# A change to a kernel

A Trainium2 kernel in Tile. Each change is traced through the code before it is run; then its result is given, and at the end why.

## The inputs

From the reference program:

~~~python
D_MODEL = 1024
BATCH = 1
SEQ = 1024
DEPTH = 2
N_MIXERS = 2
N_MLSTM_LAYERS = (DEPTH + 1) // 2
N_CONV_LAYERS = DEPTH // 2
MLSTM_INNER = 2 * D_MODEL
MLSTM_HEADS = 4
MLSTM_HEAD_DIM = MLSTM_INNER // MLSTM_HEADS
QKV_BLOCK = 4
MLSTM_CONV = 4
CHUNK = 64
CONF_KERNEL = 31
D_FF = 2816
FFN_CONV = 3
EPS = 1e-6
kernel_name = "hybrid_mlstm_conformer_convffn_adaln"
_first_inputs = setup_inputs
_narrow_inputs = setup_inputs
~~~

The reference program's inputs, by name, type and shape:

~~~text
x: float32 [1, 1024, 1024]
c: float32 [1, 1024]
ada_w: float32 [2, 1024, 6144]
ada_b: float32 [2, 6144]
norm_mix_g: float32 [2, 1024]
norm_ffn_g: float32 [2, 1024]
final_g: float32 [1024]
mlstm_w_up: float32 [1, 1024, 4096]
mlstm_conv_w: float32 [1, 4, 2048]
mlstm_conv_b: float32 [1, 2048]
mlstm_wq: float32 [1, 512, 4, 4]
mlstm_wk: float32 [1, 512, 4, 4]
mlstm_wv: float32 [1, 512, 4, 4]
mlstm_w_if: float32 [1, 6144, 8]
mlstm_b_if: float32 [1, 8]
mlstm_ln_w: float32 [1, 2048]
mlstm_skip: float32 [1, 2048]
mlstm_w_down: float32 [1, 2048, 1024]
conf_w_pw1: float32 [1, 1024, 2048]
conf_b_pw1: float32 [1, 2048]
conf_dw_w: float32 [1, 31, 1024]
conf_dw_b: float32 [1, 1024]
conf_ln_g: float32 [1, 1024]
conf_ln_b: float32 [1, 1024]
conf_w_pw2: float32 [1, 1024, 1024]
conf_b_pw2: float32 [1, 1024]
ffn_w_up: float32 [2, 1024, 5632]
ffn_conv_w: float32 [2, 3, 5632]
ffn_conv_b: float32 [2, 5632]
ffn_w_down: float32 [2, 2816, 1024]
~~~

## The kernel

This version passes the check below. Parts that the changes do not touch are left out, as marked.

~~~python
from contextlib import ExitStack
from itertools import chain
import concourse.bass as bass
import concourse.tile as tile
from concourse import mybir
from concourse._compat import with_exitstack
F32 = mybir.dt.float32
F32R = mybir.dt.float32r
AF = mybir.ActivationFunctionType
ALU = mybir.AluOpType
PSUM = bass.MemoryType.PSUM
DRAM = bass.MemoryType.DRAM
P = 128
D = 1024
S = 1024
DEPTH = 2
KB = D // P
HS = 512
NHALF = S // HS
INNER = 2048
IB = INNER // P
HEADS = 4
CB = IB // HEADS
DH = INNER // HEADS
NJ = S // P
# ... lines 26 to 31 left out
LINE = 64
BIG = 1.0e30
GUARD_MAX = 1.0e17
PAR = {}
_n = 0
for _name, _w in (
# ... lines 38 to 42 left out
    ("mcb", IB),
    ("lnw", IB),
    ("skip", IB),
    ("fcw", DEPTH * FK * 2 * FB),
    ("fcb", DEPTH * 2 * FB),
# ... lines 48 to 54 left out
    ("wq", IB * 4),
    ("wv", IB * 4),
# ... lines 57 to 65 left out
NCON = _n
# ... lines 67 to 72 left out
def trunk(ctx, tc, a):
    nc = tc.nc
    v, sc, gp, pe = nc.vector, nc.scalar, nc.gpsimd, nc.tensor
    dma = nc.sync.dma_start
    main = ctx.enter_context(tc.tile_pool(name="main", bufs=1))
    hpool = ctx.enter_context(tc.tile_pool(name="hpool", bufs=16))
    wpool = ctx.enter_context(tc.tile_pool(name="wpool", bufs=3))
    tpool = ctx.enter_context(tc.tile_pool(name="tpool", bufs=4))
    psum = ctx.enter_context(tc.tile_pool(name="psum", bufs=8, space=PSUM))
    dpool = ctx.enter_context(tc.tile_pool(name="dpool", bufs=1, space=DRAM))
    def phase(name, bufs=1, side=None):
        return tc.tile_pool(name=name, bufs=bufs, side=side, reuse_waits="tile")
    uid = [0]
    def nm(s):
        uid[0] += 1
        return f"{s}_{uid[0]}"
    def ps(shape=(P, HS)):
        return psum.tile(list(shape), F32, tag="ps", name=nm("ps"), padded_shape=[P, HS])
# ... lines 91 to 97 stand in the diff
        dims = {
            "ada_b": (DEPTH, 48),
            "gmix": (DEPTH, KB),
            "gffn": (DEPTH, KB),
            "mcw": (MK, IB),
            "fcw": (DEPTH, FK, 2 * FB),
            "fcb": (DEPTH, 2 * FB),
# ... lines 105 to 112 left out
        return par[:, o + i : o + i + left]
    ones = main.tile([P, P], F32, name="ones")
    gp.memset(ones, 1.0)
# ... lines 116 to 118 left out
    def open_x(side):
        x_es[0] = ExitStack()
        pool = x_es[0].enter_context(phase(nm("xpool"), side=side))
        x_[0] = pool.tile([P, KB, S], F32, name=nm("x"))
        acc_[0] = pool.tile([P, HS], F32, name=nm("acc"))
    def close_x():
        x_es[0].close()
    mod = main.tile([P, DEPTH, 48], F32, name="mod")
    sclA = main.tile([P, DEPTH, 2, KB], F32, name="sclA")
    ada_ = []
    def raw_tile(pool=wpool, bufs=3):
        return pool.tile([P, 1024], F32, tag="raw", name=nm("raw"), bufs=bufs)
    def ada_product(layer, b):
        crep, take = ada_
        w = take()
        dma(w, a["ada"][layer, b])
        v.scalar_tensor_tensor(w, w, 1.0, crep, ALU.mult, ALU.mult, accum_out=mod[:, layer, b : b + 1])
    def ada_bias(layer, b0, b1):
        o, _ = PAR["ada_b"]
        o += 48 * layer
        m = mod[:, layer, b0:b1]
        v.tensor_tensor(m, m, par[:, o + b0 : o + b1], ALU.add)
    def ada_block(layer, b):
        ada_product(layer, b)
        ada_bias(layer, b, b + 1)
# ... lines 144 to 156 stand in the diff
        v.scalar_tensor_tensor(
            sclA[:, layer, which, k0:k1], mod[:, layer, b + k0 : b + k1], 1.0, g[:, k0:k1], ALU.add, ALU.mult
        )
    def split(raw, out_hi, out_lo, engine=None):
        sc.copy(out_hi, raw)
        (engine or v).tensor_tensor(out_lo, raw, out_hi.bitcast(F32), ALU.subtract)
    def double(pool=wpool, tag="wu", bufs=3):
        return pool.tile([P, 2, 2 * HS], F32R, tag=tag, name=nm(tag), bufs=bufs)
    def load_weight(src, tag="wu", pool=wpool, bufs=3, ahead=30, engine=None, take=None):
        with tc.high_priority(ahead):
# ... lines 167 to 175 left out
            for i in range(2):
                t = take()
                split(r[:, i * n : i * n + n], t[:, 0, :n], t[:, 1, :n], engine)
                w.append(t)
            return w, n // P
    PASS = ((0, 0), (0, 1), (1, 0))
    def proj_k(o, w, acts, k, nk):
        tiles, n = w
        t, c = tiles[k // n], k % n * P
# ... lines 185 to 197 left out
    def inverse_rms(total):
        r = t512()[:, : total.shape[-1]]
        sc.activation(r, total, AF.Sqrt, scale=1.0 / D, bias=epst)
# ... lines 201 to 204 left out
    def htile():
        return operand(hpool)
    HALVES = ((0, HS), (HS, S))
    LAST = ((0, HS), (HS, HS + HS // 2), (HS + HS // 2, S))
    class Norm:
        PARTS = HALVES
        def __init__(self, x, layer, which):
            self.x, self.layer, self.which = x, layer, which
            self.acts = [[], []]
            self.r = [None] * len(self.PARTS)
            self.squared = [0] * len(self.PARTS)
        def affine(self, k):
            layer, which = self.layer, self.which
            b = 24 * which + k
            return sclA[:, layer, which, k : k + 1], mod[:, layer, b : b + 1]
        def square(self, h, k):
            c0, c1 = self.PARTS[h]
            xs = self.x[:, k, c0:c1]
            acc = acc_[0][:, : c1 - c0]
            if k == 0:
                sc.activation(acc, xs, AF.Square)
            else:
                s = t512()[:, : c1 - c0]
                sc.activation(s, xs, AF.Square)
                v.tensor_tensor(acc, acc, s, ALU.add)
            self.squared[h] += 1
        def stats(self, h):
            if self.r[h] is None:
# ... lines 233 to 236 left out
                pe.matmul(o, ones, acc_[0][:, : c1 - c0], start=True, stop=True)
                self.r[h] = inverse_rms(o)
        def apply(self, h, k):
# ... lines 240 to 242 left out
            t = t512()
            v.scalar_tensor_tensor(t, self.x[:, k, h * HS : (h + 1) * HS], A, self.r[h], ALU.mult, ALU.mult)
            hl = htile()
            sc.activation(hl[:, 0], t, AF.Identity, bias=sh)
            v.scalar_tensor_tensor(hl[:, 1], t, sh, hl[:, 0].bitcast(F32), ALU.add, ALU.subtract)
            self.acts[h].append(hl)
    class FfnNorm(Norm):
        def __init__(self, layer):
            super().__init__(x_[0], layer, 1)
            self.spill = dpool.tile([P, KB, S], F32, name=nm("x_d"))
        def plain(self, h, k):
            A, sh = self.affine(k)
            xs = self.x[:, k, h * HS : (h + 1) * HS]
            v.scalar_tensor_tensor(xs, xs, A, self.r[h], ALU.mult, ALU.mult)
            sc.activation(xs, xs, AF.Identity, bias=sh)
            return xs
        def square(self, h, k):
            sl = slice(h * HS, (h + 1) * HS)
            dma(self.spill[:, k, sl], self.x[:, k, sl])
            super().square(h, k)
        def apply(self, h, k):
            xs = self.plain(h, k)
            hl = htile()
# ... lines 266 to 287 stand in the diff
            hl = htile()
            sc.activation(hl[:, 0], xs, AF.Identity, scale=A, bias=sh)
            sc.activation(xs, xs, AF.Identity, scale=A, bias=sh)
            v.tensor_tensor(hl[:, 1], xs, hl[:, 0].bitcast(F32), ALU.subtract)
            self.acts[h].append(hl)
    class FinalNorm(Norm):
        PARTS = LAST
        def __init__(self):
            super().__init__(x_[0], 0, 0)
        def square(self, h, k):
            super().square(h, k)
# ... lines 299 to 301 left out
        def apply(self, h, k):
            c0, c1 = self.PARTS[h]
            xs = self.x[:, k, c0:c1]
            v.tensor_tensor(xs, xs, self.r[h], ALU.mult)
# ... lines 306 to 308 left out
    def follow(make):
        def step(h, m):
            if (h, m) == (0, 0):
                norms.append(make())
# ... lines 313 to 327 left out
    class Ready:
        def __init__(self, make, then):
            self.acts = [[], []]
            self.make, self.then = make, then
# ... lines 332 to 336 left out
    class Weights:
        def __init__(self, srcs):
            self.srcs = list(srcs)
            self.tiles = []
        def load(self, n, **kw):
            while len(self.tiles) < min(n, len(self.srcs)):
                self.tiles.append(load_weight(self.srcs[len(self.tiles)], **kw))
# ... lines 344 to 347 left out
    def up_stream(ws, src, n, lead=3, both=False):
# ... lines 349 to 409 left out
    class Forms:
        LATE = ("s1", "raw1", "raw0")
        def __init__(self, g, val, one, engine=None):
            self.src, self.one, self.engine = (g, val), one, engine
            self.raw = [None, None]
            self.s1_ = None
            self.summed = False
        def load(self, i):
            if self.raw[i] is None:
                self.raw[i] = raw_tile()
                dma(self.raw[i], self.src[i])
            return self.raw[i][:, :HS], self.raw[i][:, HS:]
# ... lines 422 to 431 left out
        def early(self, keep=True):
# ... lines 433 to 451 left out
        def late(self, *what):
# ... lines 453 to 466 left out
    class Seven:
        def __init__(self, forms, right, n):
            self.forms, self.right, self.n = forms, right, n
            self.banks = [None] * 7
            self.done = set()
            self.part = None
# ... lines 473 to 509 left out
    class Operands:
        FORMS = ("b11", "b21", "t1", "t3", "b22", "t2", "t4")
        def __init__(self, p_d, t_d, hx):
            self.p_d, self.t_d, self.hx = p_d, t_d, hx
            self.kept = None
            self.free, self.places, self.right = [], [{}], [None]
        def sums(self, j, g, spare):
            h0, h1 = slice(0, HS), slice(HS, S)
            if j % 2 == 0:
                self.kept = t1, b12 = t512(), t512()
# ... lines 520 to 529 left out
        def take(self):
            pool = self.free.pop(0)
            return operand(pool), pool
        def add(self, n=-1):
            self.places.append({name: [] for name in self.FORMS})
            self.right.append({name: [] for name in self.FORMS})
        def release(self, name):
            self.free += self.places[-2].pop(name)
            right = self.right[-1]
            while len(self.free) >= len(self.FORMS) and len(right["t4"]) < CHUNK // 2:
                self.forms(CHUNK * (len(self.right) - 2) + 2 * len(right["t4"]))
        def forms(self, j):
            b11, b2, t13, t42 = t512(), raw_tile(), self.extra[0](), self.extra[1]()
# ... lines 543 to 545 left out
            dma(t42, self.t_d[j // 2][:, 1])
            halves = lambda t: (t[:, :HS], t[:, HS:])
            (b21, b22), (t1, t3), (t4, t2) = halves(b2), halves(t13), halves(t42)
            for name, src in zip(self.FORMS, (b11, b21, t1, t3, b22, t2, t4)):
                t, place = self.take()
                split(src, t[:, 0], t[:, 1])
# ... lines 552 to 557 stand in the diff
        p_d = [dpool.tile([P, S], F32, name=nm("p_d")) for _ in range(FB)]
        with ExitStack() as es_h:
            hx = es_h.enter_context(phase(nm("hx"), 3 * HALF, side=side))
            t_d = [dpool.tile([P, 2, S], F32, name=nm("t_d")) for _ in range(CHUNK)]
            ops = Operands(p_d, t_d, hx)
            with ExitStack() as es_u:
                ux = es_u.enter_context(phase(nm("ux"), side=side))
                down = ffn_up(layer, normed, p_d, hx, ux, es_u, other, ops)
            open_x(other)
            for k in range(KB):
                dma(x_[0][:, k, :], normed.spill[:, k, :])
            ffn_down(layer, down, p_d, ops, following, other)
    def ffn_up(layer, normed, p_d, hx, ux, es_u, other, ops):
        pairs = {}
        def pair(j, one):
            pairs[j] = Forms(a["fup"][layer, j], a["fup"][layer, FB + j], one)
            pairs[j].early(j >= LEAD)
        LEAD = 3
        for j in range(LEAD):
            pair(j, lambda: operand(hx))
        right = {"b11": normed.acts[0][:HALF], "b21": normed.acts[0][HALF:]}
        seven = [Seven(pairs[j], right, HALF) for j in range(LEAD)]
        u = {}
        def channel(b, pool=ux):
            t = pool.tile([P, S + LINE], F32, tag="u", name=nm("u"), bufs=2 + (pool is ux))
            u[b] = t[:, : FK - 1 + S]
# ... lines 584 to 586 left out
        def evacuate(j, s, q):
# ... lines 588 to 595 left out
            def ready(name, at):
# ... lines 597 to 599 left out
                if name in ("c11", "c12") and {"c11", "c12"} <= s.ready:
                    s.gate = conv(j)
                    sc.activation(s.gate, s.gate, AF.Silu)
# ... lines 603 to 625 left out
        x = normed.x
        at = lambda k, h: x[:, k, h * HS : (h + 1) * HS]
        for name in ("t1", "t3", "b22", "t2", "t4"):
            right[name] = []
        def form(name, src, take):
            t = take()
            split(src, t[:, 0], t[:, 1])
            right[name].append(t)
# ... lines 634 to 638 left out
        low, high = range(HALF), range(HALF, KB)
        for k in low:
            normed.plain(1, k)
# ... lines 642 to 645 left out
        for j in (1, 2):
            pairs[j].first()
            pairs[j].form("s1", pairs[j].s1_)
            if j == 1:
                pairs[0].late("raw1")
        for j in range(LEAD):
            both_of(j, 2)
        for k in high:
            normed.plain(1, k)
        for k in low:
            sub(at(k, 1), at(HALF + k, 1), at(k, 1))
        for k in low:
            form("t3", at(k, 1), near)
        pairs[0].late("raw0")
        pairs[1].late("raw1")
# ... lines 661 to 664 left out
        for k in low:
            sub(at(HALF + k, 1), at(HALF + k, 1), at(k, 0))
        for k in high:
            form("t2", at(k, 1), far)
        for k in high:
            sub(at(k, 0), at(k, 0), at(k, 1))
        for k in high:
            form("t4", at(k, 0), far)
# ... lines 673 to 679 stand in the diff
        def conv(b):
            taps = [pv("fcw", layer, t, b) for t in range(FK)]
            c = rx.tile([P, S], F32, tag="c", name=nm("c"), bufs=2)
            sc.activation(c, body(b), AF.Identity, scale=taps[FK - 1], bias=pv("fcb", layer, b))
            for i in range(FK - 2, -1, -1):
                v.scalar_tensor_tensor(c, u[b][:, i : i + S], taps[i], c, ALU.mult, ALU.add)
            return c
        pairs[1].one = pairs[2].one = more
        pairs[1].late("s2")
        for j, q in ((0, 5), (0, 4), (0, 6), (1, 4), (1, 6), (1, 5), (2, 3), (2, 6), (2, 4), (2, 5)):
            both_of(j, q)
            if (j, q) == (0, 6):
                pairs[2].late("raw1")
            elif (j, q) == (1, 4):
                pairs[1].late("s4")
                pairs[2].late("raw0")
            elif (j, q) == (1, 5):
                pair(LEAD, more)
                pairs[LEAD].load(1)
            elif (j, q) == (2, 6):
                pairs[LEAD].late("s1", "raw1")
        for name in ops.FORMS:
            ops.places[0][name] = [hx if name in ("b22", "t2", "t4") else hpool] * HALF
        ops.add()
        down = None
        for j in range(LEAD, FB):
# ... lines 706 to 715 stand in the diff
                    s.forms.late("raw0")
                evacuate(j, s, q)
                if j + 1 < FB:
                    if q == 1:
                        pair(j + 1, more)
                        pairs[j + 1].load(1)
                    elif q == 6:
                        pairs[j + 1].late("s1", "raw1")
                else:
                    ops.release(PRODUCTS[q][1])
                    if q == 1:
                        down = down_forms(layer, 0, 0, single(wpool, "raw", 3))
                    elif q == 6:
                        down.late("s1", "raw1")
                    elif q == 5:
                        down.late("raw0")
        return down
    def down_forms(layer, c, m, one):
        f = Forms(a["fdownS"][layer, c, m], a["fdownS"][layer, c, m + 1], one)
        f.early()
        f.load(1)
        return f
    def ffn_down(layer, forms, p_d, ops, following, other):
        x = x_[0]
        gate = lambda m: mod[:, layer, 40 + m : 41 + m]
        with phase(nm("dx"), side=other) as dx:
# ... lines 742 to 744 left out
            def last(h):
# ... lines 746 to 750 left out
                acts[h].append(t)
            ws = Weights([a["fdownP"][layer, m] for m in range(KB)])
            place = lambda: ops.take()[0]
            lead = 3
            for c in range(2):
                right = ops.right[-1]
                if c == 0:
                    ops.add()
                s = Seven(forms, right, CHUNK // 2)
# ... lines 760 to 772 left out
                for m in range(0, KB, 2):
# ... lines 774 to 776 left out
                    for n, q in enumerate(ORDER if m else (0, 1, 2, 3, 6, 4, 5)):
# ... lines 778 to 781 left out
                        if m == KB - 2:
                            if c == 0:
                                ops.release(PRODUCTS[q][1])
                            else:
                                ops.free += ops.places[-1].pop(PRODUCTS[q][1])
                        if (m + 2, c) != (KB, 1):
                            if q == 1:
                                forms = down_forms(layer, c + (m + 2) // KB, (m + 2) % KB, one)
                            elif q == 6:
                                forms.late("s1", "raw1")
                            elif q == 5 and m == KB - 2:
                                forms.late("raw0")
                        elif q in (1, 6, 5):
                            ws.load(1 + (1, 6, 5).index(q))
# ... lines 796 to 800 left out
                        if q == 0:
                            k1 = t512()
                            sc.copy(k1, o[0])
# ... lines 804 to 807 left out
                        elif q == 2:
                            k5 = t512()
                            sc.copy(k5, o[2])
                        elif q == 4:
                            v.tensor_tensor(k1, k1, o[4], ALU.add)
                            v.tensor_tensor(k5, k5, k1, ALU.add)
                            residual(k5, gate(m + 1), m + 1, HS)
                            residual(k1, gate(m), m, HS)
                            residual(k1, gate(m + 1), m + 1, 0)
# ... lines 817 to 822 left out
            os = [ps() for _ in range(lead)]
            for k in range(REST):
                for i in range(lead):
                    proj_k(os[i], ws.tiles[i], acts[0], k, REST)
            for h, (c0, c1) in enumerate(LAST if layer == DEPTH - 1 else HALVES):
                for m in range(KB):
                    ws.load(m + 3, take=place)
                    w = ws.tiles[m]
                    at = c0 % HS
                    o = os[m] if not h and m < lead else proj(w, [t[:, :, at : at + c1 - c0] for t in acts[c0 // HS]])
                    residual(o, gate(m), m, c0)
# ... lines 834 to 840 stand in the diff
        v_d = [dpool.tile([NJ, P, DH], F32, name=f"v_d{h}") for h in range(HEADS)]
        rows_d = dpool.tile([2, HEADS, S], F32, name="rows_d")
        if True:
            m4 = keep.tile([P, 2, IB, 4], F32, name="m4")
            biases = keep.tile([P, HEADS, NJ, NJ], F32, name="biases")
            vmean = keep.tile([P, HEADS, NJ], F32, name="vmean")
# ... lines 847 to 853 stand in the diff
                gp.memset(g.bitcast(F32), 0.0)
            grow = k1.tile([16, S], F32, name="grow")
            gtok = k1.tile([P, NJ, 8], F32, name="gtok")
# ... lines 857 to 865 stand in the diff
                wkx = wxt[:, : IB * 16].rearrange("p (j i o) -> p j i o", j=IB, i=4)
                wif = [
                    wxt[:, IB * 16 + n * IB * 32 : IB * 16 + (n + 1) * IB * 32].rearrange(
                        "p (j g o) -> p j g o", j=IB, g=8
                    )
                    for n in range(3)
                ]
                wq = pv("wq").rearrange("p (j o) -> p j o", j=IB)
                wv = pv("wv").rearrange("p (j o) -> p j o", j=IB)
                def fold(out, wsmall, wide, n):
                    b = wsmall.rearrange("p j (u o) -> p j u o", u=1).broadcast_to([P, IB, n, 4])
                    v.tensor_tensor(wide, wide, b, ALU.mult)
                    v.tensor_reduce(out, wide, mybir.AxisListType.X, ALU.add)
                wk4 = mp.tile([P, IB, 4], F32, name="wk4", bufs=1)
                dma(wk4, a["wk"])
                g1 = mp.tile([P, IB, 8], F32, name="g1", bufs=1)
                g1k = mp.tile([P, IB, 8], F32, name="g1k", bufs=1)
                mm = mp.tile([P, IB, 4], F32, name="mm", bufs=1)
# ... lines 884 to 889 left out
                v.tensor_scalar(mm, mm, float(DH) ** -0.5, None, ALU.mult)
                m4r = mp.tile([P, 2, IB, 4], F32R, name="m4r", bufs=1)
# ... lines 892 to 894 left out
            ada_[1] = ada_tiles(k1, 2)
            es_x0.close()
            T1_AT, T1_ENG = IB - 2, v
            with ExitStack() as es_z:
                es_u = ExitStack()
                mp = es_u.enter_context(phase("m1", 2))
                def post(j, u, xc, xr):
                    gs = gst[j % 2]
                    gp.tensor_copy(gs[:, 0:8], g1r[:, 0, j, :].bitcast(F32))
                    gp.tensor_copy(gs[:, 8:16], g1r[:, 1, j, :].bitcast(F32))
                    for h in range(NHALF):
                        sl = slice(h * HS, (h + 1) * HS)
                        og = ps()
                        pe.matmul(og, gs, xr[h][:, 0], start=True, stop=False)
                        pe.matmul(og, gs, xr[h][:, 1], start=False, stop=True)
                        if j == 0:
                            v.tensor_copy(grow[:, sl], og[:16, :])
                        else:
                            v.tensor_tensor(grow[:, sl], og[:16, :], grow[:, sl], ALU.add)
                    bv = mp.tile([P, 160], F32, tag="bv", name=nm("bv"))[:, :137]
                    gp.tensor_tensor(
                        bv[:, 0:128].rearrange("p (n o) -> p n o", o=4),
                        wv[:, j : j + 1, :].broadcast_to([P, 32, 4]),
                        mask4.rearrange("p (n u) -> p n u", u=1).broadcast_to([P, 32, 4]),
                        ALU.mult,
                    )
                    gp.tensor_copy(bv[:, 128:137], g2[:, j, :])
                    vt = mp.tile([P, NJ, P], F32, tag="vt", name=nm("vt"))
                    hd, jj = divmod(j, CB)
                    for J0 in range(0, NJ, 3):
                        n = min(3, NJ - J0)
                        ov = ps()
                        for q in range(n):
                            t0 = MK - 1 + (J0 + q) * P
                            pe.matmul(
                                ov[:, q * 137 : (q + 1) * 137], u[:, t0 : t0 + P], bv, start=True, stop=True
                            )
                        o3 = ov[:, : n * 137].rearrange("p (q c) -> p q c", c=137)
                        sc.copy(vt[:, J0 : J0 + n, :], o3[:, :, 0:128])
                        gt = gtok[:, J0 : J0 + n, :]
                        if j == 0:
                            v.tensor_copy(gt, o3[:, :, 128:136])
                        else:
                            v.tensor_tensor(gt, gt, o3[:, :, 128:136], ALU.add)
                        vm = vmean[:, hd, J0 : J0 + n]
                        o1 = o3[:, :, 136:137].rearrange("p q u -> p (q u)")
                        if jj == 0:
                            v.tensor_copy(vm, o1)
                        else:
                            v.tensor_tensor(vm, vm, o1, ALU.add)
                    dma(v_d[hd][:, :, jj * P : (jj + 1) * P].rearrange("j s c -> s j c"), vt)
                B = normed.acts
                right = {}
                def form(name, p, q, take, engine):
                    right[name] = []
                    for x, y in zip(right[p], right[q]):
                        t = take()
                        d, lo = t512(), t[:, 1]
                        v.tensor_tensor(d, x[:, 0].bitcast(F32), y[:, 0].bitcast(F32), ALU.subtract)
                        engine.tensor_tensor(lo, x[:, 1].bitcast(F32), y[:, 1].bitcast(F32), ALU.subtract)
                        v.tensor_tensor(d, d, lo.bitcast(F32), ALU.add)
# ... lines 956 to 961 stand in the diff
                    sc.copy(us[i][:, MK - 1 + h * HS : MK - 1 + (h + 1) * HS], o)
                    if h == NHALF - 1:
                        u = us[i]
                        xc = xcs[i] = mp.tile([P, S], F32, tag="xc", name=nm("xc"))
                        sc.activation(xc, u[:, MK - 1 :], AF.Identity, scale=pv("mcw", MK - 1, i), bias=pv("mcb", i))
# ... lines 967 to 979 stand in the diff
                            form("t1", "b12", "b11", lambda: operand(zt), T1_ENG)
                        if i == IB - 1:
                            break
                pairs, outs = {}, {}
                def pair(j):
                    pairs[j] = Forms(a["mup"][IB + j], a["mup"][IB + KB + j], z1)
                    pairs[j].early()
                def step(j, q, multiply=True):
# ... lines 988 to 990 left out
                    def tile(n, tag):
                        def get():
                            if (j, n) not in outs:
                                outs[j, n] = zp.tile([P, S], F32, tag=tag, name=nm(tag))
                            return outs[j, n]
                        return get
                    top, bottom = tile(0, "zg"), tile(1, "zv")
                    def ready(name, at):
                        n, h = int(name[1]) - 1, int(name[2]) - 1
                        t = (top, bottom)[n]()
                        sc.activation(t[:, h * HS : (h + 1) * HS], at, AF.Silu)
# ... lines 1002 to 1006 left out
                z1 = single(wpool, "raw", 3)
                for j in both:
                    pair(j)
                pairs[0].late("raw0")
                seven = {j: Seven(pairs[j], right, HALF) for j in both}
# ... lines 1012 to 1018 stand in the diff
                zp = es_z.enter_context(phase("z", 2, side="right"))
                for j in both:
                    step(j, 0, False)
                def gates():
                    v.tensor_scalar(vmean, vmean, -1.0 / DH, None, ALU.mult)
                    og = ps()
                    for J in range(NJ):
                        pe.matmul(
                            og[:, J * 8 : (J + 1) * 8],
                            grow[:, J * P : (J + 1) * P],
                            sel16[:16, :8],
# ... lines 1030 to 1057 left out
                    v.tensor_tensor(tmp, tmp, y, ALU.mult)
                    v.tensor_tensor(lg, lg, tmp, ALU.add)
                    v.scalar_tensor_tensor(lg, f, 0.0, lg, ALU.min, ALU.subtract)
                    v.tensor_tensor_scan(g, ones[:R, :], lg, 0.0, ALU.mult, ALU.add)
# ... lines 1062 to 1066 left out
                    row = gpool.tile([1, 2, HEADS, NJ], F32, name="grow2", bufs=1)
# ... lines 1068 to 1095 left out
                    for d in range(1, NJ):
# ... lines 1097 to 1100 left out
                        v.tensor_tensor(dst, src, row[:, 0, :, d - 1 : NJ - 1], ALU.add)
                    yield
                    ok = ps()
                    pe.matmul(
                        ok[:, : HEADS * NJ * NJ],
                        ones[:1, :],
# ... lines 1107 to 1124 left out
                pairs[0].late("s1", "raw1")
                step(0, 2)
                step(0, 5)
                pairs[1].late("s1", "raw1")
# ... lines 1129 to 1132 left out
                form("t4", "b21", "t2", htile, gp)
                step(0, 4)
                pairs[1].late("raw0")
                for q in (6, 4, 5):
                    if q == 6:
                        step(0, 6)
                    step(1, q)
                    if q == 6:
                        pair(2)
                        pairs[2].load(1)
                    elif q == 4:
                        pairs[2].late("s1", "raw1")
# ... lines 1145 to 1153 stand in the diff
                            pair(j + 1)
                            pairs[j + 1].load(1)
                        elif q == 6 and j + 1 < KB:
                            pairs[j + 1].late("s1", "raw1")
                        if q == 2:
                            next(gate_steps, None)
                scale_of(0, 1, 0, KB)
            es1.close()
            with phase("m2", 2) as mp, phase("m2w", 2) as wp:
                spilled = (hn_d, xc_d, sz_d)
                early = {}
                def tail(n):
                    early[n, 0] = gated(n, 0, spilled, htile())
                    early[n, 1] = gated(n, 1, spilled, htile())
                finish = attention(mp, wp, xc_d, v_d, hn_d, rows_d, m4, biases, vmean, tail)
                def ready(h, k):
                    return early[k, h] if (k, h) in early else gated(k, h, spilled, htile())
                ws = Weights(a["mdown"][m] for m in range(KB))
                ws.load(1, tag="vr", pool=mp, bufs=3)
                stream = up_stream(ws, Ready(ready, finish), KB, 3)
                stream = chain([next(stream)], stream)
        return stream, spilled
    def attention(mp, wp, xc_d, v_d, hn_d, rows_d, m4, biases, vmean, tail):
# ... lines 1177 to 1179 left out
        def load_keys(hd):
            xr, ms = [], []
            for cc in range(CB):
                j = hd * CB + cc
                m = mp.tile([P, 2, P], F32R, tag="ms", name=nm("ms"), bufs=4)
                for i in range(2):
                    gp.tensor_tensor(
# ... lines 1187 to 1189 left out
                        ALU.mult,
                    )
                ms.append(m)
                r = raw_tile()
                dma(r, xc_d[j])
                ts = [htile() for _ in range(NHALF)]
                for h, t in enumerate(ts):
                    split(r[:, h * HS : (h + 1) * HS], t[:, 0], t[:, 1])
                xr.append(ts)
            heads[hd] = [xr, ms, None]
# ... lines 1200 to 1213 left out
        def queries(hd, hf):
            xr, ms, _ = heads[hd]
# ... lines 1216 to 1239 left out
        def scores(hd, hf, I):
            xr = heads[hd][0]
# ... lines 1242 to 1267 left out
            if I == 0:
                un["acc"] = wp.tile([P, HS], F32, tag="acc", name=nm("acc"))
                gp.tensor_copy(un["acc"], w)
            else:
                acc = un["acc"][:, vlo:]
# ... lines 1273 to 1320 left out
        LAG = 2
# ... lines 1322 to 1326 left out
        for n in range(len(items) + LAG):
# ... lines 1328 to 1339 left out
            if n >= LAG:
                hd, hf, I = items[n - LAG]
# ... lines 1342 to 1349 left out
    def gated(j, h, spilled, t):
        hn_d, xc_d, sz_d = spilled
        sl = slice(h * HS, (h + 1) * HS)
        r = raw_tile()
        hn, xc = r[:, :HS], r[:, HS:]
        sz = t512()
        dma(hn, hn_d[j][:, sl])
        dma(xc, xc_d[j][:, sl])
        dma(sz, sz_d[j][:, sl])
        sc.activation(xc, xc, AF.Identity, scale=pv("skip", j))
        v.scalar_tensor_tensor(hn, hn, pv("lnw", j), xc, ALU.mult, ALU.add)
        v.tensor_tensor(hn, hn, sz, ALU.mult)
        split(hn, t[:, 0], t[:, 1])
        return t
    def mlstm_down(stream, spilled, following):
        L = 0
        x = x_[0]
# ... lines 1367 to 1383 stand in the diff
            for h in range(NHALF):
                for m in range(KB):
                    o = proj(load_weight(a["mdown"][KB + m]), g[h])
                    residual(o, gate(m), m, h * HS)
# ... lines 1388 to 1395 stand in the diff
        tail = [b for h in range(NHALF) for j in range(TAIL, KB) for b in (j, KB + j)]
        ws = Weights([a["pw1"][b] for b in order + tail] + [a["pw2"][m] for h in range(NHALF) for m in range(KB)])
        stream = up_stream(ws, normed, len(order), 2)
        stream = chain([next(stream)], stream)
        x_d = dpool.tile([P, KB, S], F32, name="x_d")
        for k in range(KB):
            dma(x_d[:, k, :], x_[0][:, k, :])
        close_x()
        es_y = ExitStack()
        yp = es_y.enter_context(phase("cy", side="right"))
        ys = [yp.tile([P, S], F32, name=f"cy{j}") for j in range(KB)]
        gb2 = yp.tile([P, LINE], F32, name="gb2")[:, :KB]
        scale = [yp.tile([P, HS], F32, name=f"csc{h}") for h in range(NHALF)]
        v.tensor_tensor(gb2, mod[:, L, 16:24], pv("bpw2"), ALU.mult)
        s8 = [[], []]
        def layer_norm(h):
            at = [ys[j][:, h * HS : (h + 1) * HS] for j in range(KB)]
            om = ps()
            for j in range(KB):
                pe.matmul(om, ones, at[j], start=j == 0, stop=j == KB - 1)
            for j in range(KB):
                v.scalar_tensor_tensor(at[j], om, -1.0 / D, at[j], ALU.mult, ALU.add)
            yield
            ov = ps()
            for j in range(KB):
                t = t512()
                sc.activation(t, at[j], AF.Square)
                pe.matmul(ov, ones, t, start=j == 0, stop=j == KB - 1)
            yield
            r = scale[h]
            sc.activation(r, ov, AF.Sqrt, scale=1.0 / D, bias=epst)
            v.reciprocal(r, r)
            yield
            for j in range(KB):
                t = t512()
                v.scalar_tensor_tensor(t, at[j], pv("clng")[:, j : j + 1], r, ALU.mult, ALU.mult)
                sc.activation(t, t, AF.Silu, bias=pv("clnb")[:, j : j + 1])
                s8[h].append(htile())
                split(t, s8[h][j][:, 0], s8[h][j][:, 1])
                yield
        def steps(g, n):
            for _ in range(n):
                next(g, None)
        cp_es = ExitStack()
        cp = cp_es.enter_context(phase("conf", 2))
        dwb4 = cp.tile([P, LINE], F32, name="dwb4", bufs=1)[:, :32]
        dma(dwb4, a["dwb4"])
        phases, us, bands_ = {}, {}, {}
# ... lines 1444 to 1471 left out
        def glu(j, h, o, og):
# ... lines 1473 to 1476 left out
            else:
                if h == 0:
                    us[j] = cp.tile([P, S + LINE], F32, tag="cu", name=nm("cu"), bufs=4)
# ... lines 1480 to 1511 left out
        def filler(n):
            while n and slow:
# ... lines 1514 to 1516 left out
                except StopIteration:
                    slow.pop(0)
        os = {}
        for i, h, o in stream:
            b = order[i]
            os[b, h] = o
            if b >= KB:
                j = b - KB
                glu(j, h, os.pop((j, h)), os.pop((b, h)))
                if h:
                    slow.append(conv_dve(j, 0, S if j < WIDE else HS))
            filler(RATE)
        normed_at = lambda h, b: (ws.get(len(order) + 2 * (KB - TAIL) * h + b), normed.acts[h])
        ready = []
        first = layer_norm(0)
        for h in range(NHALF):
            for j in range(TAIL, KB):
# ... lines 1534 to 1536 left out
                if h and j > TAIL:
                    steps(first, (1, 1, 2)[j - TAIL - 1])
                og = proj(*normed_at(h, n + 1))
                while ready:
                    ready.pop(0)()
# ... lines 1542 to 1544 left out
                if h and j == TAIL:
                    filler(-1)
                    slow += [conv_dve(i, HS, S) for i in range(WIDE, ON_PE)]
                elif h:
                    steps(first, (1, 2, 2)[j - TAIL - 1])
                ready.append(lambda j=j, h=h: conv_pe(j, h))
        steps(first, KB)
        lead = 3
        n0 = len(order) + len(tail)
        ws.load(n0 + lead)
        os = [ps() for _ in range(lead)]
        for k in range(KB):
            for i in range(lead):
                proj_k(os[i], ws.tiles[n0 + i], s8[0], k, KB)
        filler(-1)
# ... lines 1560 to 1565 stand in the diff
            dma(x[:, k, :], x_d[:, k, :])
        steps(second, 1)
        for k in range(KB):
            sc.activation(x[:, k, :], x[:, k, :], AF.Identity, bias=gb2[:, k : k + 1])
        for h in range(NHALF):
            for m in range(KB):
                w = ws.get(n0 + h * KB + m)
# ... lines 1573 to 1603 stand in the diff
    ffn(0, norms[-1], follow(lambda: Norm(x_[0], 1, 0)), "left", "right")
    conformer(norms[-1], follow(lambda: FfnNorm(1)))
    ffn(1, norms[-1], follow(FinalNorm), "right", "left")
    final = norms[-1]
    final.stats(len(LAST) - 1)
    for k in range(KB):
        final.apply(len(LAST) - 1, k)
    close_x()
def layout(inp):
# ... lines 1613 to 1620 left out
    def small(w):
        return w.reshape(IB, P, 4).transpose(1, 0, 2).reshape(P, IB * 4)
# ... lines 1623 to 1643 left out
    par = np.concatenate([parts[k] for k in PAR], axis=1)
    con = np.zeros((P, NCON), np.float32)
    o = CON["ident"][0]
    con[:, o : o + P] = np.eye(P)
    o = CON["posmask"][0]
    con[:, o : o + P] = np.tril(np.full((P, P), BIG), -1)
    o = CON["mask4"][0]
    con[:, o : o + 32] = np.arange(P)[:, None] // 4 == np.arange(32)[None]
    sel16 = np.zeros((P, 48), np.float32)
# ... lines 1653 to 1703 left out
~~~

## The check

Each version is built for the chip and then run in the instruction-level simulator with its race detector on. The run must end, and the outputs must be finite and agree with the reference within bounds. A version can fail by a data race, a semaphore race, a deadlock, NaN or inf, wrong values, a read of memory that it has not written, or a refusal by the build. The simulator fills memory that was never written with NaN and refuses most reads of bytes that still belong to an earlier tile. Tile gives a tile its slot at its first write; tiles of one tag take their slots in the order in which the code first writes them, while other ready work may be reordered; a deadlock over slots is found when the kernel is built.

## Change 1, to the kernel above

~~~diff
--- before.py
+++ after.py
@@ -91,7 +91,6 @@
     def t512(dt=F32, tag="t512"):
         return tpool.tile([P, HS], dt, tag=tag, name=nm(tag))
     par = main.tile([P, NPAR], F32, name="par")
-    dma(par, a["par"])
     def pv(name, *idx):
         o, w = PAR[name]
         i = 0
@@ -144,13 +143,15 @@
     def ada_tiles(pool, bufs):
         return lambda: pool.tile([P, D], F32, tag="ada", name=nm("ada"), bufs=bufs)
     blocks_left = [[(0, b) for b in range(16, 48)], [(1, b) for b in range(48)]]
-    def adas(layer, n):
-        some = blocks_left[layer][:n]
-        del blocks_left[layer][:n]
-        for l, b in some:
-            ada_product(l, b)
-        if some:
-            ada_bias(layer, some[0][1], some[-1][1] + 1)
+    def adas(n):
+        for layer in range(DEPTH):
+            some = blocks_left[layer][:n]
+            del blocks_left[layer][:n]
+            n -= len(some)
+            for l, b in some:
+                ada_product(l, b)
+            if some:
+                ada_bias(layer, some[0][1], some[-1][1] + 1)
     def scale_of(layer, which, k0, k1):
         g = pv("gmix" if which == 0 else "gffn", layer)
         b = 24 * which + 8
@@ -266,22 +267,53 @@
             split(xs, hl[:, 0], hl[:, 1])
             self.acts[h].append(hl)
     class FirstNorm(Norm):
+        EARLY = 2
+        def fetch(self, n):
+            for k in range(len(self.rows), n):
+                tiles = []
+                for b in (KB + k, k):
+                    w = ada_[1]()
+                    dma(w, a["ada"][0, b])
+                    tiles.append((w, b))
+                self.rows.append(tiles)
+        def row(self, k):
+            self.fetch(k + 1)
+            if k < self.known:
+                return
+            self.known = k + 1
+            for w, b in self.rows[k]:
+                v.scalar_tensor_tensor(w, w, 1.0, ada_[0], ALU.mult, ALU.mult, accum_out=mod[:, 0, b : b + 1])
+                ada_bias(0, b, b + 1)
+            scale_of(0, 0, k, k + 1)
+        def __init__(self, *args):
+            super().__init__(*args)
+            self.rows, self.known = [], 0
         def stats(self, h):
             sl = slice(h * HS, (h + 1) * HS)
             if h:
                 for k in range(0, KB, 2):
                     dma(self.x[:, k : k + 2, sl], a["x"][:, k : k + 2, sl])
             o = ps()
-            for k in range(KB):
-                s = t512()
-                sc.activation(s, self.x[:, k, sl], AF.Square)
-                pe.matmul(o, ones, s, start=k == 0, stop=k == KB - 1)
+            if h:
+                for k in range(KB):
+                    s = t512()
+                    sc.activation(s, self.x[:, k, sl], AF.Square)
+                    pe.matmul(o, ones, s, start=k == 0, stop=k == KB - 1)
+            else:
+                acc = t512()
+                sc.activation(acc, self.x[:, 0, sl], AF.Square)
+                for k in range(1, KB):
+                    s = t512()
+                    sc.activation(s, self.x[:, k, sl], AF.Square)
+                    v.tensor_tensor(acc, acc, s, ALU.add)
+                pe.matmul(o, ones, acc, start=True, stop=True)
+                with tc.high_priority(400):
+                    for k in range(self.EARLY):
+                        self.row(k)
             self.r[h] = inverse_rms(o)
         def apply(self, h, k):
-            if h == 0:
-                ada_block(0, 8 + k)
-                ada_block(0, k)
-                scale_of(0, 0, k, k + 1)
+            self.row(k)
+            self.fetch(min(KB, k + 3))
             A, sh = self.affine(k)
             xs = self.x[:, k, h * HS : (h + 1) * HS]
             v.tensor_tensor(xs, xs, self.r[h], ALU.mult)
@@ -552,6 +584,7 @@
                 self.right[-1][name].append(t)
                 self.places[-1][name].append(place)
     HALF = KB // 2
+    LATER = 16
     CHUNK = 8
     REST = FB - 2 * CHUNK
     def ffn(layer, normed, following, side, other):
@@ -673,7 +706,7 @@
         close_x()
         rx = es_u.enter_context(phase(nm("rx"), side=other))
         ops.extra = [lambda t=t: rx.tile([P, 1024], F32, tag=t, name=nm(t)) for t in ("ra", "rb")]
-        if blocks_left[1]:
+        if layer == 0:
             ada_[:] = ops.extra[0](), ops.extra[1]
             dma(ada_[0], crep_d)
         more = single(rx, "w1", 1)
@@ -706,10 +739,10 @@
             s = Seven(pairs.pop(j), right, HALF)
             s.ready = set()
             if j < FB - 1:
-                adas(1, 2 if j < 5 else 1)
-                if layer == 0 and not blocks_left[1]:
-                    scale_of(1, 0, 0, KB)
-                    scale_of(1, 1, 0, KB)
+                if layer == 0 and j > LEAD and len(blocks_left[1]) > LATER:
+                    adas(1)
+                    if len(blocks_left[1]) == LATER:
+                        scale_of(1, 0, 0, KB)
             for n, q in enumerate(ORDER):
                 s.product(q)
                 if n == 0 and s.forms.s1_ is not None and not hasattr(s.forms, "s2"):
@@ -834,7 +867,7 @@
                     following(h, m)
                     if not h and m >= 1 and len(acts[1]) < REST:
                         last(1)
-    def mlstm(normed, x0, keep, k1, es1, es_x0, xp):
+    def mlstm(normed, x0, keep, k1, es1, es_x0, xp, con):
         xc_d = [dpool.tile([P, S], F32, name=f"xc_d{j}") for j in range(IB)]
         sz_d = [dpool.tile([P, S], F32, name=f"sz_d{j}") for j in range(IB)]
         hn_d = [dpool.tile([P, S], F32, name=f"hn_d{j}") for j in range(IB)]
@@ -847,7 +880,6 @@
             mask4 = cv("mask4")
             g2 = k1.tile([P, IB, 9], F32, name="g2")
             sel16 = k1.tile([P, 48], F32, name="sel16")
-            dma(sel16, a["sel16"])
             g1r = k1.tile([P, 2, IB, 8], F32R, name="g1r")
             gst = [k1.tile([P, P], F32R, name=f"gst{i}") for i in range(2)]
             for g in gst:
@@ -857,9 +889,16 @@
             lead = 3
             ws = Weights([a["mup"][j] for j in range(IB)])
             ws.load(1, tag="wux", pool=xp, bufs=1, ahead=0)
+            normed.fetch(1)
+            dma(par, a["par"])
+            dma(sel16, a["sel16"])
+            dma(con, a["con"])
+            ws.load(2, ahead=0)
+            normed.fetch(2)
             ws.load(lead, ahead=0)
             stream = up_stream(ws, normed, IB, lead, True)
             stream = chain([next(stream)], stream)
+            dma(crep_d, crep)
             with phase("m0", 1) as mp:
                 wxt = mp.tile([P, IB * 4 * 4 + 3 * IB * 8 * 4], F32, name="wxt")
                 dma(wxt, a["wx"])
@@ -956,6 +995,7 @@
                         split(d, t[:, 0], t[:, 1])
                         right[name].append(t)
                 us, xcs, xrs = {}, {}, {}
+                LAG = 2
                 for i, h, o in stream:
                     if h == 0:
                         us[i] = conv_tile(mp, MK)
@@ -967,13 +1007,14 @@
                         for t in range(MK - 2, -1, -1):
                             v.scalar_tensor_tensor(xc, u[:, t : t + S], pv("mcw", t, i), xc, ALU.mult, ALU.add)
                         sc.activation(xc, xc, AF.Silu)
-                        xr = mp.tile([P, 2, S], F32R, tag="xr", name=nm("xr"), bufs=2)
+                        xr = mp.tile([P, 2, S], F32R, tag="xr", name=nm("xr"), bufs=3)
                         split(xc, xr[:, 0], xr[:, 1])
                         xrs[i] = [xr[:, :, h * HS : (h + 1) * HS] for h in range(NHALF)]
                         dma(xc_d[i], xcs[i])
-                        adas(0, 1)
-                        if i:
-                            post(i - 1, us.pop(i - 1), xcs.pop(i - 1), xrs.pop(i - 1))
+                        if i >= 3:
+                            adas(1)
+                        if i >= LAG:
+                            post(i - LAG, *(t.pop(i - LAG) for t in (us, xcs, xrs)))
                         if i == T1_AT:
                             right.update(b11=B[0][:HALF], b21=B[0][HALF:], b12=B[1][:HALF], b22=B[1][HALF:])
                             zt = es_z.enter_context(phase("zt", HALF, side="right"))
@@ -1012,7 +1053,8 @@
                 for j in both:
                     seven[j].ready = set()
                     seven[j].product(0)
-                post(IB - 1, us.pop(IB - 1), xcs.pop(IB - 1), xrs.pop(IB - 1))
+                for j in range(IB - LAG, IB):
+                    post(j, *(t.pop(j) for t in (us, xcs, xrs)))
                 es_u.close()
                 tp = es_z.enter_context(phase("z3", 2 * HALF))
                 gpool = es_z.enter_context(phase("m1g", 1))
@@ -1145,9 +1187,9 @@
                 for j in range(2, KB):
                     s = seven[j] = Seven(pairs[j], right, HALF)
                     s.ready = set()
-                    adas(0, 3)
                     for n, q in enumerate(ORDER):
                         step(j, q)
+                        adas(n < 7 - (j > 5))
                         if n == 0:
                             pairs[j].late("raw0")
                         if q == 1 and j + 1 < KB:
@@ -1367,17 +1409,14 @@
         gate = lambda m: mod[:, L, 16 + m : 17 + m]
         for k in range(KB):
             dma(x[:, k, :], a["x"][:, k, :])
-        with phase("m3", 13) as mp:
+        with phase("m3", KB + HALF) as mp:
             g = [[], []]
-            crep = mp.tile([P, D], F32, name="crep1", bufs=1)
-            dma(crep, crep_d)
-            ada_[:] = crep, ada_tiles(mp, 1)
             def gate_next(h):
-                t = mp.tile([P, 2, HS], F32R, tag="go", name=nm("go"))
+                late = h and len(g[h]) >= HALF
+                t = htile() if late else mp.tile([P, 2, HS], F32R, tag="go", name=nm("go"))
                 g[h].append(gated(KB + len(g[h]), h, spilled, t))
             for i, h, o in stream:
                 residual(o, gate(i), i, h * HS)
-                adas(1, 1)
                 if h and i:
                     gate_next(0)
             gate_next(0)
@@ -1388,8 +1427,6 @@
                     following(h, m)
                     if not h:
                         gate_next(1)
-                    if m < KB - 2:
-                        adas(1, 1)
     def conformer(normed, following):
         L = 1
         order = [b for j in range(TAIL) for b in (j, KB + j)]
@@ -1560,6 +1597,10 @@
         ready.pop()()
         cp_es.close()
         open_x("left")
+        ca = es_y.enter_context(phase("ca", side="right"))
+        crep = ca.tile([P, D], F32, name="crep1")
+        dma(crep, crep_d)
+        ada_[:] = crep, ada_tiles(ca, 2)
         x = x_[0]
         second = layer_norm(1)
         for k in range(KB):
@@ -1573,31 +1614,33 @@
                 o = os[m] if not h and m < lead else proj(w, s8[h])
                 residual(o, mod[:, L, 16 + m : 17 + m], m, h * HS)
                 following(h, m)
-                if not h and m >= lead:
-                    steps(second, (1, 1, 2, 3, 3)[m - lead])
+                if not h:
+                    if m >= lead:
+                        steps(second, (1, 1, 2, 3, 3)[m - lead])
+                    adas(2)
+                    if m == KB - 1:
+                        scale_of(1, 1, 0, KB)
         es_y.close()
     es0, es1 = ExitStack(), ExitStack()
     mkeep = es0.enter_context(phase("mkeep"))
     mk1 = es1.enter_context(phase("mk1"))
     con = mkeep.tile([P, NCON], F32, name="con")
-    dma(con, a["con"])
     def cv(name):
         o, w = CON[name]
         return con[:, o : o + w]
     ident = cv("ident")
     crep = mk1.tile([P, D], F32, name="crep")
-    dma(crep, a["crep"])
-    sc.activation(crep, crep, AF.Silu)
     es_x0 = ExitStack()
     xp = es_x0.enter_context(phase("x0"))
     x0 = xp.tile([P, KB, S], F32, name="x0")
-    crep_d = dpool.tile([P, D], F32, name="crep_d")
-    dma(crep_d, crep)
-    ada_[:] = crep, ada_tiles(xp, 5)
     for k in range(0, KB, 2):
         dma(x0[:, k : k + 2, :HS], a["x"][:, k : k + 2, :HS])
+    dma(crep, a["crep"])
+    sc.activation(crep, crep, AF.Silu)
+    crep_d = dpool.tile([P, D], F32, name="crep_d")
+    ada_[:] = crep, ada_tiles(xp, 5)
     normed = FirstNorm(x0, 0, 0)
-    stream, spilled = mlstm(normed, x0, mkeep, mk1, es1, es_x0, xp)
+    stream, spilled = mlstm(normed, x0, mkeep, mk1, es1, es_x0, xp, con)
     es0.close()
     open_x("right")
     mlstm_down(stream, spilled, follow(lambda: FfnNorm(0)))
~~~

### Trace

1. The hunks in order.
- `dma(par, ...)` moves from the top into `mlstm`.
- `adas(n)` walks both layers.
- `FirstNorm` gains `fetch`, `row`, `rows`, `known`, and sums squares in a `t512` tile for h=0.
- `LATER = 16`; `ffn_up` loads `crep_d` if `layer == 0` and runs `adas(1)` down to 16 left.
- `mlstm` takes `con`, and loads par, sel16 and con after the first weight; `crep_d` is written after the stream's first step.
- m1: `LAG = 2`, tag `xr` 2 to 3 slots, two closing posts.
- z loop: `adas(n < 7 - (j > 5))` per product.
- m3: 12 slots, no crep copy, last four h=1 operands from `hpool`.
- conformer: pool `ca`, `adas(2)`, `scale_of(1, 1, ...)`.
- Main: the x0 loads come before crep.

2. Moved loads: is anything read before its write? `cv(...)` and `pv(...)` only slice. Before `dma(par, a["par"])` the printed code of `mlstm` has `gp.memset` calls, a weight load and `normed.fetch(1)`, which touches only `ada` tiles. The first par readers, `ada_bias` and `scale_of`, run inside `next(stream)`, after the load. con and sel16 are used in `post`, the gates and attention. Lines 116-118 are unprinted, but no printed line reads par earlier. `crep` gets its DMA and Silu before `mlstm` is called; `dma(crep_d, crep)` precedes both readers, in `ffn_up` and the conformer. `crep` inside `conformer` is a local, assigned before use. These names close.

3. `FirstNorm` over tag `ada`, 5 slots in `xp`. `fetch(1)` and `fetch(2)` write 4 tiles: blocks 8, 0, 9, 1. `stats(0)` then runs `row(0)` and `row(1)`, consuming all four. `apply(0,0)` fetches row 2: tile 5 fits, and tile 6 takes a slot freed by row 0, already earlier in the code. Middle, k=2: `row(2)` is consumed, then row 4 is fetched; rows 3 and 4 hold 4 slots. k=5 fetches row 7, k=6 and 7 nothing. For h=1, `k < self.known` returns. No cycle. The stream's first step likely uses x0 entirely, since `es_x0.close()` follows it; `ada_[1]` is then still the xp maker for every fetch.

4. The new `acc = t512()` stays live through seven `s` tiles with 4 slots. Does that jam? Slots come from a free pool: acc holds one and each `s` is freed by its add, so three rotate. `inverse_rms` then needs one more, and gets it. The operands are fp32 SBUF; `pe.matmul(o, ones, acc, start=True, stop=True)` is one 512-column bank, one group, within the bank rule the Trainium skill gives for PSUM.

5. `LAG = 2`. At trip i, `us[i]` is first written at h=0, while `us[i-1]` and `us[i-2]` still await their posts. `xr` has 3 slots: at i=2, xr0, xr1 and xr2 fit; at i=3, `post(0)` has run. For u, `conv_tile(mp, MK)` is not printed, and the pool default is 2. If it is 2, `us[2]` waits for `post(0)`, which the code places later.

6. Is that a cycle? `post(0)` needs `gst`, `xrs[0]`, `us[0]`, bv, vt and ps tiles; none is derived from `us[2]`. Tag order puts o(2,0) and o(2,1) before its `og`, and those hold 2 of 8 banks; the matmuls that write them do not need `us[2]`. bv and vt have slots whose earlier owners are earlier posts. So `post(0)` is ready work that can be scheduled while the copy into `us[2]` waits. `xc` is passed to `post` but not read there, so its two slots free after the conv, split and `dma(xc_d[i], xcs[i])`. The last trip i=15 runs `post(13)`; then `range(14, 16)` posts 14 and 15 before `es_u.close()`. The two posts follow the two `product(0)` calls, as one did; the products do not read u. Nothing closes a cycle, though u is cheaper with three slots. `xr` adds 8 KiB in m1; the total cannot be formed from the printed lines.

7. Block counts. Layer 0 has 32 blocks left, layer 1 has 48. m1: i=3..15 gives 13. z loop: j=2..5 give 7 each, j=6 and 7 give 6 each, 40 in all. 53 takes all 32 of layer 0 before `scale_of(0, 1, 0, KB)` and 21 of layer 1, leaving 27. A bool as a slice bound is legal, and `True - 1` leaves 0 for layer 1. In `ffn_up`, j=4..14 takes 11, leaving 16, and then `scale_of(1, 0, 0, KB)` runs with scale blocks 8..15 known. FB is 22, so j reaches 20 and there is room. Conformer: 8 times 2 takes blocks 32..47, then `scale_of(1, 1, 0, KB)`. The gate 16..23 and shift 24..31 of layer 1 are among the first 32. All 80 are done.

8. Is `sclA[:, 1, 1]` read before that? It is written after `following(0, 7)`. `follow`'s body is mostly left out; the printed part creates the norm at (0, 0). The statistics of half 0 need all eight k squared, complete in `following(0, 7)` at the earliest. Whether an apply also sits in that call is not printed; nothing shown puts one there.

9. Which `ada_` is live? z loop: k1 tiles, with `es1.close()` after. `mlstm_down` has no `adas` left. `ffn_up` layer 0 sets the rx tiles; they are used up to j=14, before `ops.forms` takes `extra` again at j=FB-1. The conformer sets the ca tiles, used until `es_y.close()`. No stale use.

10. m3: g[0] takes 8 `go` slots, and g[1] takes 4 before `late`: 12 = `KB + HALF`. Four more come from `hpool` after the stream has consumed its up to 16 tiles. With 8 `FfnNorm` operands that is 12 of 16, and the four are freed at the last projection.

11. Pool `ca`: crep 4 KiB plus two 4 KiB tiles, on the right above cy, after `cp_es.close()` and `open_x("left")`. Printed neighbours: hpool 64, weights 36, t512 8, x and acc 34, cy about 37, ca 12, a few for par, near 196 KiB against about 208 usable, roughly 10 KiB clear. `es_y` closes ca before cy.

12. Weighing: no fault follows from the printed lines. The riskiest access is the write of `us[i]` ahead of `post(i - LAG)`; it closes because `post` needs nothing made after `us[i]`. Lesser risks are the unseen apply order in `follow` and m1's added 8 KiB. The forecast is a pass.

Verdict before the run: it passes the check (chance of passing: 73 in 100).

### Result

The version passed the check. It also gave the right result on a Trainium2 chip.

## Why change 1 passed

A near version read memory that it had not written, or went out of bounds:

~~~text
RuntimeError: Attempt to read data for sbuf tensor sclA_78 (id: 10) accessed memory that's uninitialized
~~~

From that version to this one:

~~~diff
--- before.py
+++ after.py
@@ -1619,5 +1619,6 @@
                         steps(second, (1, 1, 2, 3, 3)[m - lead])
                     adas(2)
-        scale_of(1, 1, 0, KB)
+                    if m == KB - 1:
+                        scale_of(1, 1, 0, KB)
         es_y.close()
     es0, es1 = ExitStack(), ExitStack()
~~~

`FfnNorm.plain` and `FirstNorm.apply` get `A` from `affine`, which returns the slice `sclA[:, layer, which, k : k + 1]`. For the conformer's `FfnNorm(1)` that is `sclA[:, 1, 1]`, and change 1 moves the writing of that slice into the conformer's output loop.

There `adas(2)` runs in each of the eight h=0 trips and takes the last 16 blocks, 32 to 47. `scale_of(1, 1, 0, KB)` needs scale blocks 32 to 39, and under `if m == KB - 1:` it stands after `following(0, 7)` and before `following(1, 0)`. So it precedes any use of the finished first half in the h=1 trips.

The near version put `scale_of(1, 1, 0, KB)` after both loops, and the simulator stopped on an uninitialized read of `sclA_78`. The message gives the tensor, not the slice or the instruction. Only this placement differs: the passing version writes the slice just before the h=1 trips and the near version just after them, so the reader stands in those trips and takes its slice from `affine`. The body of `follow`, which would show the call, is mostly left out.

The deciding rule comes from the code and the message: Tile orders a read after writes already traced, so a read coded before its only write has no write to wait for. The passing run gave a right result on the chip; the near version was not run there, as far as is shown.

The trace in hindsight. Step 8 decided it: it asked whether `sclA[:, 1, 1]` is read before `scale_of`, and step 7 correctly counted 53 blocks, 27 left, 16 left, then none. But step 8 rested on the left-out body of `follow`, closing with "nothing shown puts one there". It did not name the h=1 applies as the first readers, and step 12 ranked the u slots above this place.

Steps 5 and 6 rested on the unprinted `conv_tile`, and step 11 on the unprinted size of par. The pass settles that the u, xr and ca allocations build and run; it does not show how many slots u has.

To carry over. When the computation of a scale is moved later into the loop that also feeds the next norm, find the first call in code order that can apply that norm, and check that every block and the `scale_of` stand before it.
